# A change to a kernel

A Trainium2 kernel in raw Bass. Each change is traced through the code before it is run; then its result is given, and at the end why.

## The inputs

From the reference program:

~~~python
D_MODEL = 1024
BATCH = 1
SEQ = 512
DEPTH = 2
GRID_W = 64
CTX_LEN = 256
EPS = 1e-6
F_MIN = 1e-6
A_HEAD_DIM = 128
A_HEADS = D_MODEL // (2 * A_HEAD_DIM)
A_WIDTH = A_HEADS * A_HEAD_DIM
HGRN_CHUNK = 64
B_GROUPS = 4
B_WIDTH = D_MODEL - A_WIDTH
B_GROUP_DIM = B_WIDTH // B_GROUPS
B_CHUNK = 128
EV_IN = 5 * A_WIDTH + 2 * B_WIDTH
C_WIDTH = D_MODEL // 4
C_GROUPS = 4
C_GROUP_DIM = C_WIDTH // C_GROUPS
MLA_V_DIM = 128
MLA_HEADS = (D_MODEL - C_WIDTH) // MLA_V_DIM
MLA_NOPE = 128
MLA_ROPE = 64
MLA_QK = MLA_NOPE + MLA_ROPE
Q_LORA = 384
KV_LORA = 256
OD_IN = C_WIDTH + Q_LORA + KV_LORA + MLA_ROPE
ROPE_THETA = 10000.0
ATTN_BLOCK = 128
D_FF = 2816
CONV_W = 3
HEAD_DIM = 64
MIX_WIDTH = D_MODEL
A_HEADS_2 = MIX_WIDTH // 2 // HEAD_DIM
A_PATTERNS = ((128, 1), (512, 4), (2048, 16))
B_HEADS = MIX_WIDTH // 2 // (2 * HEAD_DIM)
C_HEADS = MIX_WIDTH // HEAD_DIM
C_KV_HEADS = C_HEADS // 4
C_HALF_WINDOW = 128
Q_BLOCK = 128
A_WIDTH_2 = A_HEADS_2 * HEAD_DIM
def setup_inputs(seed=0):
    out = dict(first_inputs(seed))
    for name, value in second_inputs(seed + 1).items():
        if name != "x":
            out[name + "_2"] = value
    return out
def setup_inputs(seed=0):
    import zlib
    import numpy as np
    out = dict(_drawn_inputs(seed))
    spreads = {}
    factors = {'ctx': 6.542,
     'norm_mix_w': 7.765,
     'norm_ffn_w': 6.514,
     'ev_onorm_w': 8.0,
     'ev_vnorm_w': 8.0,
     'ev_bs': 3.59,
     'od_qa_norm_w': 8.0,
     'od_w_qb': 2.852,
     'od_kva_norm_w': 8.0,
     'od_q_norm_w': 8.0,
     'od_k_norm_w': 8.0,
     'ffn_conv_b': 8.0,
     'ada_b_2': 4.487,
     'norm_g_2': 5.438,
     'diff_lq1_2': 8.0,
     'diff_lk1_2': 8.0,
     'diff_lq2_2': 8.0,
     'diff_lk2_2': 8.0,
     'diff_subln_g_2': 8.0,
     'c_sink_2': 5.434}
    for name, (base, spread) in spreads.items():
        noise = np.random.default_rng([zlib.crc32(name.encode()), seed]).standard_normal(out[name].shape)
        drawn = base * np.exp(spread * noise) if base else spread * noise
        out[name] = jnp.asarray(drawn.astype(out[name].dtype))
    for name, factor in factors.items():
        out[name] = (out[name] * factor).astype(out[name].dtype)
    return out
~~~

## The kernel

This version passes the check below. Parts that the changes do not touch are left out, as marked.

~~~python
from contextlib import ExitStack
import itertools
import numpy as np
import concourse.bass as bass
from concourse import mybir
F32 = mybir.dt.float32
F32R = mybir.dt.float32r
U32 = mybir.dt.uint32
ALU = mybir.AluOpType
ACT = mybir.ActivationFunctionType
AX = mybir.AxisListType
P = 128
D = 1024
# ... lines 14 to 16 left out
T = S + CTX
SEGS = [(0, S), (S, CTX)]
FF = 2816
FT = FF // P
# ... lines 21 to 29 left out
LQ, LK, LD = NL, NL + 1, NL + 2
SCORE_SUMS = 3
FINEST, WIDER, LEAVES = range(SCORE_SUMS)
# ... lines 33 to 39 stand in the diff
    fg=KT, lb=8, onorm=1, cw0=3 * FT, cw1=3 * FT, cb0=FT, cb1=FT, qa=3, kva=2, qn=1, qp=1, kn=1, kp=1,
    subln=1, lam=4 * 64, sink=16,
)
def offsets(table):
    at, out = 0, {}
    for name, n in table.items():
        out[name] = (at, at + n)
        at += n
# ... lines 48 to 59 stand in the diff
    win0=(10, D), win1=(10, D), wmlp=(8, D), wout0=(8, D), up0=(2 * FT, D), down0=(FT, D), winM=(8, D), qb=(9, 3 * P), kvb=(6, 4 * P), woutM=(8, D),
    up1=(2 * FT, D), down1=(FT, D), winE=(32, D), woutE=(8, D), winC=(20, D), woutC=(8, D),
)
# ... lines 63 to 67 left out
B5 = tuple(range(5))
V_RUNS = dict(
    win0=((6, 2, 4, 256, 12, 6),), win1=((6, 2, 4, 256, 12, 6),), wmlp=((2, 2, 4, 256, 4, 6), (4, 2, 4, 256, 7, 6)),
    winE=((8, 4, 2, 512, 8, 4), (20, 4, 2, 512, 20, 4)), winC=((10, 2, 4, 256, 10, 4),),
)
LAST_SUM = dict(
    win0=lambda k: 2 * k + 1 if k < 6 else 14 + 2 * (k - 7), win1=lambda k: 2 * k + 1 if k < 6 else 14 + 2 * (k - 7),
    wmlp=lambda k: (1, 3, 6, 6, 9, 9, 11, 13)[k], wout0=lambda k: 2 * k + 1, winM=lambda k: k if k < 5 else 2 * k - 4, qb=lambda k: k, kvb=lambda k: 7 * (k // 2) + (6 if k % 2 else 3),
# ... lines 76 to 83 stand in the diff
    fa=(4, (0, 1, 2, 3)), ropeq=(3, (0, 1, 2)), fb=(2, (3, 4)),
    mS=(24, (0, 2)), mT=(24, (4,)), mV=(6, (6,)), mL=(6, (7,)), woutM=(8, B8),
    n3=(2, (6, 7)), n3d=(2, (4, 5)), up1=(44, (0, 1, 2, 3)), down1=(8, B8),
# ... lines 87 to 110 left out
NORM_STAGES = [x for x in SUMS if x in ("n0", "ro0", "ro1", "n1", "n2", "nlat", "nqk", "n3", "n4", "nB", "n5", "n6")]
ADDED = ("n0", "n1", "n3", "n5", "n6")
LAST_APART = ADDED[1:]
PAIRED = (("n2", 0), ("n4", 0))
BATCHED = dict(ro0=(range(4),), ro1=(range(4),), nlat=(range(1), range(1, 5)), nqk=(range(9), range(9, 21)), nB=(range(4),))
RS_COLS = 48
PARTED = dict(n0=0, n1=2, n2=4, n3=6, n4=7, n5=8)
DEFERRED = dict(n2="winM", n3="up1", n4="winE", n5="winC")
U_HALF = S // 2 + 2
U_SIZE = KT * 2 * U_HALF
PAIRS = dict(a=4, b=4, c=8)
PAIRS_BEFORE = dict(a=0, b=4, c=8)
UNITS_BEFORE = dict(a=0, b=16, c=32)
# ... lines 124 to 126 left out
        self.eng, self.sem, self.n = eng, sem, 0
# ... lines 128 to 143 left out
def two_blocks(nc, dram, out):
    with ExitStack() as ctx:
        def sb(name, *shape):
            return ctx.enter_context(nc.sbuf_tensor(name, [P, *shape], F32))
        def sem(name):
            return ctx.enter_context(nc.semaphore(name))
        ps = ctx.enter_context(nc.psum_tensor("ps", [P, 8, 512], F32))
        const, vecs = sb("const", CONST_N + CONST_SPARE), sb("vecs", VECS_N)
# ... lines 152 to 154 left out
        mod = sb("mod", 2, 48, 2)
# ... lines 156 to 158 left out
        cs = sb("cs", KT, 40)
# ... lines 160 to 167 left out
        ARENA = 27292
# ... lines 169 to 189 left out
        IN_ROW = parts("in_parts_row", ARENA_AT + ARENA - 3 * ADA_COLS - 4, 3, CTX)
# ... lines 191 to 211 left out
        def C(name):
            a, b = CONST_AT[name]
            return const[:, a:b]
        def V(name, k=None):
            a, b = VECS_AT[name]
            return vecs[:, a:b] if k is None else vecs[:, a + k:a + k + 1]
        def carve(*shapes, at=0):
            views = []
            for shape in shapes:
                n = int(np.prod(shape))
                v = arena[:, at:at + n]
                if len(shape) > 1:
                    names = [f"d{i}" for i in range(len(shape))]
                    v = v.rearrange(f"p ({' '.join(names)}) -> p {' '.join(names)}",
                                    **dict(zip(names[1:], shape[1:])))
# ... lines 227 to 238 left out
        ident = C("ident")
        masks = C("masks").rearrange("p (l n) -> p l n", n=P)
        bank_full = [sem(f"bank_full{b}") for b in B8]
        bank_free = [sem(f"bank_free{b}") for b in B8]
# ... lines 243 to 248 stand in the diff
        r_ready = sem("r_ready")
        t_ready = sem("t_ready")
# ... lines 251 to 256 left out
        ada_early = [sem(f"ada_early{u}") for u in range(2 * FIRST_MODS)]
        ada_full = [sem(f"ada_full{c}") for c in range(ADA_SLOTS)]
        ada_half, ada_sums = sem("ada_half"), sem("ada_sums")
        ada_row = sem("ada_row")
# ... lines 261 to 271 left out
        def bank_ap(stage, k):
            return ps[:, bank_use(stage, k)[0], :]
        def open_bank(eng, stage, k, loops=0):
# ... lines 275 to 277 left out
            return ps[:, b, :]
        def sums_done(ins, stage, k):
            ins.then_inc(bank_full[bank_use(stage, k)[0]], 1)
        def await_sums(eng, stage, k, loops=0):
            b, used = bank_use(stage, k, loops)
            eng.wait_ge(bank_full[b], used + 1)
            return ps[:, b, :]
        def taken(ins, stage, k):
            ins.then_inc(bank_free[bank_use(stage, k)[0]], 1)
# ... lines 287 to 296 left out
        def load_split(eng, stage, k, row, pairs=0):
            p, used = split_use(stage, k, pairs)
            if not (isinstance(used, int) and used == 0):
                eng.wait_ge(raw_spent[p], used)
            L = SPLIT[stage][1]
            eng.dma_start(RAW[p][:, 0:L], dram[stage][row]).then_inc(raw_full[p], 16)
# ... lines 303 to 340 left out
        def split_hi(stage, k, pairs=0, spent=None):
# ... lines 342 to 348 left out
            nc.scalar.activation(WH[p][:, 0:L], RAW[p][:, 0:L], ACT.Copy).then_inc(w_hi, 1)
# ... lines 350 to 376 left out
        def await_square_used(eng, u):
# ... lines 378 to 382 left out
            else:
                eng.wait_ge(sq_used, sum(not (last_square(*x) or first_of_pair(*x)) for x in places()[:u + 1]))
# ... lines 385 to 439 left out
        def mean(pe, stage, k, some=None):
# ... lines 441 to 443 left out
            ones = C("ones64")[:, 0:P:64] if g == 2 else C("ones")[:, 0:1]
# ... lines 445 to 566 left out
        def u_high(norm, tiles_):
            srcs, _, gains = ITEMS[norm][0][0:3]
            for k in tiles_:
                if k == 0:
                    nc.scalar.activation(UNS[norm][0][:, :, 0, S // 2:U_HALF], u_shifts(norm), ACT.Copy).then_inc(u_hi, 1)
# ... lines 572 to 586 left out
        def unscaled_sums(pe, norm, x, between):
# ... lines 588 to 590 left out
            for k in range(KT):
                if x == 0:
                    pe.wait_ge(u_lo, u_base(norm) + k + 2)
                cols = slice(k * P, (k + 1) * P)
# ... lines 595 to 647 left out
        def split_features(pe, stage, c, sums, g, kt, width, src, segs, ready=None, loops=0, pairs=0):
            wh, wl = await_parts(pe, stage, c, pairs)
            for i, s in enumerate(segs):
                bank = open_bank(pe, sums, g + i, loops)
                n = SEGS[s][1]
                for k in range(kt):
# ... lines 654 to 656 left out
                    cols = slice(k * width, k * width + P)
# ... lines 658 to 662 left out
        def split_tokens(pe, stage, c, sums, g, kt, width, m0, src, groups):
            wh, wl = await_parts(pe, stage, c)
            for group in groups:
                bank = open_bank(pe, sums, g)
                for j, t in enumerate(group):
                    for k in range(kt):
                        hi, lo = src(t, k)
                        cols = slice(k * width + m0, k * width + m0 + P)
# ... lines 671 to 677 left out
        def split_values(pe, stage, c, src):
# ... lines 679 to 681 left out
            for t in range(tiles_):
# ... lines 683 to 686 left out
                for k in range(per):
                    hi, lo = src(t, per * place + k)
                    cols = slice(k * width, (k + 1) * width)
# ... lines 690 to 733 left out
        def part_high(x, s, some=range(KT)):
            for k in some:
                nc.scalar.activation(in_part(x, s, k, 0), H[s][:, k, :], ACT.Copy).then_inc(part_hi, 1)
# ... lines 737 to 742 left out
        ADA_EARLY, = carve((2 * FIRST_MODS, 4, ADA_COLS))
        ADA_ROW, = carve((3, ADA_COLS), at=ARENA - 3 * ADA_COLS)
        ADA = [tiles(XB, 4 * ADA_COLS * c, 4, ADA_COLS) for c in range(ADA_SLOTS)]
        at = CONST_AT["masks"][0]
        LATE_W = [const[:, at + x * D:at + (x + 1) * D] for x in range(2)]
        assert at + 2 * D <= CONST_N + CONST_SPARE
# ... lines 749 to 751 left out
        LATE_SUM = cs[:, 0, 0:LATER_PER]
# ... lines 753 to 777 left out
        mlp_u = sem("mlp_u")
        mlp_tab = sem("mlp_tab")
# ... lines 780 to 786 stand in the diff
            return 2 * n - 1 if n else 0
# ... lines 788 to 795 stand in the diff
            v = ap.rearrange("p h c n -> p (h c n)").rearrange("p (g y e) -> p g y e", y=2 * m // LEAF, e=LEAF)
            return v[:, :, m // LEAF:, :] if second else v[:, :, 0:m // LEAF, :]
        def edges(w, l, m, second):
            v = EDGE[:, w, l, :, :].rearrange("p h x -> p (h x)").rearrange("p (g y) -> p g y", y=2 * m // LEAF)
            v = v[:, :, m // LEAF:] if second else v[:, :, 0:m // LEAF]
            return v.unsqueeze(3).to_broadcast([*v.shape, LEAF])
        def half(ap, m, second):
# ... lines 803 to 809 left out
        def readout_items(r):
            return [([Y[:, 2 * r + j, a:a + n]], (C("ones"), P), [V("onorm", 0)], [Y[:, 2 * r + j, a:a + n]], None)
# ... lines 812 to 814 left out
        def lat_items():
            q = [M_QL[:, k, :] for k in range(3)]
            items = [(q, (C("ones"), 3 * P), [V("qa", k) for k in range(3)], q, None)]
            for s in range(2):
                kv = [seg_of(M_KV, k, s) for k in range(2)]
                items.append((kv, (C("ones"), 2 * P), [V("kva", k) for k in range(2)], kv, None))
            for s in range(2):
                pe_ = [seg_of(M_PE, 0, s)]
                items.append((pe_, (C("ones64"), 64), [V("kp", 0)], pe_, None))
            return items
        def qk_items():
            heads = [(M_QN[:, h, :], C("ones"), P, V("qn", 0)) for h in range(6)]
            heads += [(M_QP[:, j, :], C("ones64"), 64, V("qp", 0)) for j in range(3)]
            heads += [(seg_of(M_KN, h, s), C("ones"), P, V("kn", 0)) for h in range(6) for s in range(2)]
            return [([x], (o, w), [g], [x], None) for x, o, w, g in heads]
        def subln_items():
            return [([HL[:, 4 + h, :]], (C("ones"), P), [small[:, 6:7]], [HL[:, 4 + h, :]], None) for h in range(4)]
        def final_items():
            return [([XL[:, k, :] for k in range(KT)], (C("ones"), D), [V("fg", k) for k in range(KT)],
# ... lines 834 to 841 left out
        DOWN_BEFORE = dict(down0=0, down1=RUN - 1)
# ... lines 843 to 898 left out
        def await_values(eng, kind, u):
            p, i = divmod(u, 4)
            if i == 3:
                await_sums(eng, kind + "V", p)
# ... lines 903 to 908 left out
        def column(tile, kind, u, x):
            p, i = divmod(u, 4)
            return tile[:, (PAIRS_BEFORE[kind] + p) % 2, i, x:x + 1]
        ITEMS = dict(
            n0=modulated(0, 0, (0, 1), "n0"), ro0=readout_items(0), ro1=readout_items(1), n1=modulated(0, 1, (0, 1), "n1"),
# ... lines 914 to 941 left out
                    scale(stage, k)
        block = ctx.enter_context(nc.Block())
# ... lines 944 to 961 stand in the diff
            load_mods(range(2))
            for k in range(4, 10):
                load_split(sp, "win0", k, k)
# ... lines 965 to 981 stand in the diff
            sp.dma_start(XL, dram["xl"]).then_inc(x_in, 16)
            sp.dma_start(XC, dram["xc"]).then_inc(x_in, 16)
            for k in range(4, 8):
                load_split(sp, "wmlp", k, k)
            def late_vector(to, x):
                sp.dma_start(to, dram["late_c"][x]).then_inc(late_c, 16)
            def late_pair(stage, q):
                first, _ = LATER[stage]
                m = LATER_PER * first + 2 * q
                for x in range(2):
                    if not (isinstance(q, int) and m == 0):
                        sp.wait_ge(late_used, m + (x - 1))
                    sp.dma_start(LATE_W[x], dram["late_w"][m + x]).then_inc(late_full[x], 16)
            def load_up(stage):
                n, pairs, lag = SPLIT[stage][0], 2 * LATER[stage][1], 3 if stage == "up0" else 7
                for k in range(lag + 1):
                    load_split(sp, stage, k, k)
# ... lines 999 to 1009 left out
                if stage == "up0":
                    last = (lag + pairs) // 2
                    with sp.Fori(first, last) as i:
                        for k in range(2):
                            load_split(sp, stage, k, i * 2 + k, i)
                            late_pair(stage, i * 2 + (k - lag))
                    load_split(sp, stage, 0, 2 * last, last)
                    late_pair(stage, pairs - 1)
                    load_split(sp, stage, 1, 2 * last + 1, last)
                    last += 1
                else:
                    last = first + pairs - 1
                    with sp.Fori(first, last) as i:
                        for k in range(2):
                            load_split(sp, stage, k, i * 2 + k, i)
                        late_pair(stage, i + (1 - first))
                if last < n // 2:
                    with sp.Fori(last, n // 2) as i:
                        for k in range(2):
                            load_split(sp, stage, k, i * 2 + k, i)
# ... lines 1030 to 1038 left out
            for stage, (n, _) in SPLIT.items():
# ... lines 1040 to 1045 left out
                if stage == "woutM":
                    for k in range(2):
                        load_split(sp, stage, k, k)
# ... lines 1049 to 1052 left out
                if stage == "winE":
                    with sp.Fori(0, 4) as i:
                        for k in range(2):
                            load_split(sp, stage, k, i * 2 + k, i)
# ... lines 1057 to 1059 left out
                with sp.Fori(first // 2, n // 2) as i:
                    for k in range(2):
                        load_split(sp, stage, k, i * 2 + k, i)
                if n % 2:
                    load_split(sp, stage, n - 1, n - 1)
                if stage == "winM":
                    await_all_taken(sp, "down0")
                    await_sums(sp, "winM", 1)
                    for name, to in (("cos", M_COS), ("sin", M_SIN)):
                        sp.dma_start(to, dram[name]).then_inc(m_tab, 16)
                    for name, to in (("cc", M_CC), ("dft", M_DFT)):
                        sp.dma_start(to, dram[name]).then_inc(m_dft, 16)
                if stage == "winE":
                    for k in range(2):
                        load_split(sp, "woutE", k, k)
# ... lines 1075 to 1077 left out
                if stage == "winC":
                    for k in range(2):
                        load_split(sp, "woutC", k, k)
# ... lines 1081 to 1086 left out
        def _(pe):
            def mod_sums(g):
                if g:
                    pe.wait_ge(ada_row, g)
                for half in range(2):
                    u = 2 * g + half
                    v = u - 2 * FIRST_MODS
                    if v < 0:
                        pe.wait_ge(ada_early[u], 16)
                        w = ADA_EARLY[:, u, :, :]
# ... lines 1097 to 1111 stand in the diff
            pe.wait_ge(const_in, 32)
            pe.wait_ge(cs_ready, 3)
            for g in range(FIRST_MODS):
# ... lines 1115 to 1117 left out
                for k in range(2):
                    if g == 3:
                        mean(pe, "n0", k)
                    if g == 4:
                        spread(pe, "n0", k)
            mod_turn(FIRST_MODS - 1)
            def first_chunks(x, stage):
                for s in range(2):
                    for c in range(2):
                        split_features(pe, stage, c, stage, 2 * c + s, KT, P, in_parts(x), (s,),
                                       ready=None if c else in_there(pe, x) if x else h_there(pe, "n0"))
# ... lines 1129 to 1139 left out
            def hgrn(r):
                SS, SK, SU = (f"{x}{r}" for x in ("hgS", "hgK", "hgU"))
                if r == 0:
                    first_chunks(0, "win0")
                for c in range(2, 10):
                    win_chunk(r, c)
                def scores(n):
# ... lines 1147 to 1172 left out
                    for h in range(2):
                        for c in range(2):
                            ins = nc.tensor.transpose(bank[:, h, c, :], WK[:, w, LD, h, c, :], ident)
# ... lines 1176 to 1200 left out
                    sums_done(ins, SU, 2 * n + 1)
                for n in range(7):
# ... lines 1203 to 1215 stand in the diff
            hgrn(0)
            hgrn(1)
            for c in range(2, 8):
                mlp_chunk(c)
            pe.wait_ge(ada_row, len(MODS))
# ... lines 1221 to 1234 left out
            def ffn(l, segs, norm, after):
# ... lines 1236 to 1250 left out
                for x in range(2):
                    def hidden(c, pairs, start, stop):
# ... lines 1253 to 1256 left out
                        for s in segs:
                            a, n = SEGS[s]
                            per = S // n
                            for m in range(KT // 2):
# ... lines 1261 to 1264 left out
                                for j in range(2):
                                    hi, lo = (g[:, j, a:a + n] for g in hidden_parts(l, x, c))
                                    cols = slice(S * j + m * P, S * j + (m + 1) * P)
                                    MM = nc.tensor.matmul
                                    MM(to, wh[:, cols], hi, start=start and m % per == 0 and j == 0, stop=False,
# ... lines 1270 to 1284 left out
            def project_both():
                parted_ = lambda s, k: tuple(y_part(k, x)[:, SEGS[s][0]:sum(SEGS[s])] for x in range(2))
                for half in range(2):
                    for c in range(2):
                        wh, wl = await_parts(pe, "wout0", c)
                        for s, (a, n) in enumerate(SEGS):
                            bank = bank_ap("wout0", 2 * c + s) if half else open_bank(pe, "wout0", 2 * c + s)
                            for k in range(KT // 2 * half, KT // 2 * (half + 1)):
# ... lines 1293 to 1295 left out
                                cols = slice(k * P, (k + 1) * P)
# ... lines 1297 to 1337 left out
            sums_done(nc.tensor.matmul(bank[:, :], C("rot"), M_PE[:, 0, 0:S], start=True, stop=True), "ropek", 0)
            for h in range(6):
                wh, wl = await_parts(pe, "kvb", h)
                MM = nc.tensor.matmul
                if h % 2 == 0:
                    for j in range(2):
                        for s, (_, n) in enumerate(SEGS):
                            bank = open_bank(pe, "kvb", key_sum(h + j, s))[:, 0:n]
                            for k in range(2):
                                hi, lo = seg_of(KVH, k, s), seg_of(KVL, k, s)
                                cols = slice((2 * k + j) * P, (2 * k + j + 1) * P)
# ... lines 1349 to 1352 left out
                else:
                    for t in range(6):
# ... lines 1355 to 1357 left out
                        for k in range(2):
                            hi, lo = (x[:, k, t * P:(t + 1) * P] for x in (KVH, KVL))
                            cols = slice(2 * k * P, 2 * (k + 1) * P)
# ... lines 1361 to 1382 left out
                sums_done(nc.tensor.matmul(bank[:, :], C("rot"), M_QP[:, j, :], start=True, stop=True), "ropeq", j)
# ... lines 1384 to 1459 left out
            def attention(kind):
# ... lines 1461 to 1484 left out
                def values(u):
# ... lines 1486 to 1491 left out
                    for j, t in enumerate(kts):
                        for x in sets:
                            half = slice(0, P) if kind == "b" else slice(64 * x, 64 * x + 64)
# ... lines 1495 to 1501 left out
                def norms(p):
# ... lines 1503 to 1505 left out
                    for i in range(4):
                        for x in range(1 if kind == "b" else 2):
                            half = slice(0, P) if kind == "b" else slice(64 * x, 64 * x + 64)
# ... lines 1509 to 1522 left out
            def half_sums(c):
                x, first = divmod(c, 3)
                wh, wl = await_parts(pe, "woutE", c)
                for m in range(2):
                    bank = bank_ap("woutE", 2 * first + m) if x else open_bank(pe, "woutE", 2 * first + m)
                    for k in range(KT // 2):
# ... lines 1529 to 1532 left out
                        cols = slice((KT // 2 * m + k) * P, (KT // 2 * m + k + 1) * P)
# ... lines 1534 to 1536 left out
                        MM(bank[:, :], wh[:, cols], hi, start=begin, stop=False, skip_group_check=True)
                        MM(bank[:, :], wh[:, cols], lo, start=False, stop=False, skip_group_check=True)
                        ins = MM(bank[:, :], wl[:, cols], hi, start=False, stop=end, skip_group_check=True)
# ... lines 1540 to 1567 left out
        def _(act):
            A = nc.scalar.activation
            act.wait_ge(const_in, 32)
            act.wait_ge(cs_ready, 1)
            A(cs[:, :, 8], V("c"), ACT.Silu).then_inc(cs_ready, 1)
            A(cs[:, :, 9], V("cc"), ACT.Silu).then_inc(cs_ready, 1)
            act.wait_ge(lb_step, 3)
            A(small[:, 72:80], small[:, 72:80], ACT.Exp)
# ... lines 1576 to 1582 stand in the diff
                square("n0", k, j)
                if k and j in (2, 4, 6):
                    mod_row(j // 2 - 1)
            mod_row(3)
            for k in range(2):
                root("n0", k)
            mod_row(4)
            mod_row(5)
            for k in range(2):
                split_hi("win0", k)
            for k in range(2):
                shift_high("n0", k)
            def y_high(y, to, n):
                for k in range(KT):
                    A(to[:, k, :], y[:, k, 0:n], ACT.Copy).then_inc(y_hi, 1)
            def hgrn(r):
                win, SS, SK, SU = (f"{x}{r}" for x in ("win", "hgS", "hgK", "hgU"))
                if r:
                    act.wait_ge(hg_diff, 12)
                for c, i in ((0, 0), (1, 0), (0, 1), (1, 1), (2, 0), (2, 1), (3, 0), (3, 1)):
                    (d, j), (a, n), g = divmod(c, 2), SEGS[i], 2 * c + i
# ... lines 1604 to 1607 left out
                if r == 0:
                    for s in range(2):
                        shift_even("n0", s)
# ... lines 1611 to 1622 left out
                def turned_keys(n):
                    if n >= 2:
                        await_sums(act, SU, 2 * (n - 2))
                    elif r:
                        await_sums(act, "hgU0", 2 * (n + 4))
                    bank = await_sums(act, SK, keys_sum(n))
                    taken(A(KD[:, n % 2, :, :, :].rearrange("p h c n -> p (h c n)"), bank[:, :], ACT.Copy), SK, keys_sum(n))
                def exps(n, x):
# ... lines 1631 to 1652 left out
                    elif r:
                        await_sums(act, "hgU0", 2 * (n + 3) + 1)
# ... lines 1655 to 1660 left out
                following = "wmlp" if r else "win1"
                for n in range(7):
                    g = step_mods(r, n)
                    if n < 6:
                        turned_keys(n)
                    if n == 6:
                        await_sums(act, SU, 11)
                        if r == 0:
# ... lines 1669 to 1675 stand in the diff
                    if n == 4:
                        for k in range(2):
# ... lines 1678 to 1680 left out
                        part_high(r + 1, 0, range(4))
                    if n == 5:
# ... lines 1683 to 1689 stand in the diff
                load_table(ROOT)
                for k in range(4):
# ... lines 1692 to 1714 left out
            for k in range(KT // 2):
                A(y_part(k, 0), Y[:, k, :], ACT.Copy).then_inc(y_hi, 1)
# ... lines 1717 to 1728 left out
            def ffn(l, segs, after):
                up, down = f"up{l}", f"down{l}"
                ns = len(segs)
                width = sum(SEGS[s][1] for s in segs)
                def gate_pair(c, i, ahead_=True):
# ... lines 1734 to 1738 left out
                    if c and isinstance(i, int) and i == FT // 2 - 1:
                        A(hidden_parts(l, 0, 0)[0], inner_pair(0, width), ACT.Copy).then_inc(g_hi, 1)
# ... lines 1741 to 1758 left out
                for x in range(2):
                    def g_high(c, i=0):
                        A(hidden_parts(l, x, c)[0], inner_pair(c, width, i), ACT.Copy).then_inc(g_hi, 1)
# ... lines 1762 to 1778 left out
            for k in range(KT // 2, KT):
                act.wait_ge(y_ready, k - KT // 2 + 1)
                A(y_part(k, 0), Y[:, k, :], ACT.Copy).then_inc(y_hi, 1)
# ... lines 1782 to 1822 left out
            for g, to in enumerate(dst):
# ... lines 1824 to 1841 left out
                if g == 8:
                    for k in range(3):
# ... lines 1844 to 1847 left out
                        A(QLH[:, k, :], M_QL[:, k, :], ACT.Copy).then_inc(lat_hi, 1)
# ... lines 1849 to 1851 left out
            for g in range(9):
                if g == 4:
                    for s in range(2):
                        await_taken(act, *spread_sum("nlat", 1 + s))
                    A(KVH, M_KV, ACT.Copy).then_inc(lat_hi, 1)
# ... lines 1857 to 1876 left out
            def part_keys(first, last):
                for what, x in M_PARTED[first:last]:
# ... lines 1879 to 1888 left out
                    if what == "t":
                        A(high[0], whole, ACT.Copy)
                        A(high[1][64:128, :], whole[64:128, :], ACT.Copy).then_inc(qk_hi, 1)
                    else:
                        A(high, whole, ACT.Copy).then_inc(qk_hi, 1)
# ... lines 1894 to 1941 left out
            def attention(kind):
                n = 4 * PAIRS[kind]
                for u in range(n + 2):
# ... lines 1945 to 1958 left out
                    if kind == "b" and 6 <= u < 10:
                        if u == 6:
                            await_taken(act, "aL", 3)
                        A(YH[:, u - 6, :], HL[:, u - 6, :], ACT.Copy).then_inc(y_hi, 1)
# ... lines 1963 to 1976 left out
            for k in range(KT // 2, KT):
                act.wait_ge(y_ready, k + 1)
                A(YH[:, k, :], HL[:, k, :], ACT.Copy).then_inc(y_hi, 1)
# ... lines 1980 to 2004 left out
        def _(pool):
            TT = nc.gpsimd.tensor_tensor
            def differences(r, n, between=None):
# ... lines 2008 to 2011 left out
                elif r:
                    await_sums(pool, "hgS0", score_sum(n + 4, LEAVES))
# ... lines 2014 to 2020 left out
                TT(wk(w, LQ).rearrange("p h (x e) -> p h x e", e=LEAF), by_leaf,
                   mids.to_broadcast([P, 2, CTX // LEAF, LEAF]), ALU.subtract).then_inc(hg_diff, 1)
# ... lines 2023 to 2052 left out
            for name, to in (("vnw", VNW), ("bsb", BSB), ("wst", WST)):
                pool.dma_start(to, dram[name]).then_inc(mlp_tab, 16)
# ... lines 2055 to 2057 left out
            for stage, (n, _) in SPLIT.items():
# ... lines 2059 to 2081 left out
                if stage == "kvb":
# ... lines 2083 to 2085 left out
                    for c in range(2, 6):
                        for k in QK_MEANS[c - 2]:
                            if k >= 9:
                                await_taken(pool, "kvb", key_sum(*divmod(k - 9, 2)))
                            pool_square("nqk", k, 0)
                        split_lo(stage, c)
                    for k in range(11, 21):
                        await_taken(pool, "kvb", key_sum(*divmod(k - 9, 2)))
# ... lines 2094 to 2127 left out
        def _(dve):
            step = Step(dve, dve_step)
            TT, TS, STT = nc.vector.tensor_tensor, nc.vector.tensor_scalar, nc.vector.scalar_tensor_tensor
            nc.vector.memset(cs[:, :, :], 0.0).then_inc(cs_ready, 1)
            dve.wait_ge(const_in, 32)
            step.mark(nc.vector.memset(small[:, 0:1], EPS))
            TT(small[:, 72:80], V("lb"), V("lb"), ALU.subtract).then_inc(lb_step, 1)
            lam = V("lam").rearrange("p (a n) -> p a n", a=4)
# ... lines 2136 to 2138 left out
            step.mark(TS(small[:, 6:7], V("subln", 0), 1.0 - LAM_INIT, None, ALU.mult))
            dve.wait_ge(lam_sem, 1)
            step.link(nc.vector.reciprocal(small[:, 80:88], small[:, 72:80]))
            step.link(TT(small[:, 72:80], small[:, 72:80], small[:, 80:88], ALU.mult))
            step.link(TT(small[:, 56:64], small[:, 72:80], small[:, 72:80], ALU.subtract))
            step.mark(TS(small[:, 64:72], small[:, 56:64], -1.0, 1.0, ALU.mult, ALU.add))
# ... lines 2145 to 2153 stand in the diff
                for t in range(2):
                    dve.wait_ge(late_full[t], group * 32 + (16 * half + 16))
                    nc.vector.tensor_tensor_reduce(LATE_W[t], LATE_W[t], vectors[x + t], 1.0, 0.0, ALU.mult, ALU.add,
                                                   LATE_SUM[:, x + t:x + t + 1]).then_inc(late_used, 1)
                if half:
                    dve.wait_ge(late_used, group * 4 + 4)
            def late_first(i, c):
                m, ab = mod.rearrange("p l k v -> p (l k v)"), VECS_AT["ab1"][0]
# ... lines 2162 to 2170 left out
            def gains(l, which):
                o, n = 24 * which + 8, 1 if l and which else 2
                step.mark(STT(gain[:, 2 * l + which, :, 0:n], mod[:, l, o:o + 8, 0:n], 1.0,
                              V(("nm", "nf")[which] + str(l)).unsqueeze(2).to_broadcast([P, KT, n]), ALU.add, ALU.mult))
            for k, j in squared("n0"):
                if j:
                    add_square("n0", k, j)
                if k and j in (4, 6):
                    mod_column(j // 2 - 2)
            for k in range(2):
                invert("n0", k)
            for g in range(2, FIRST_MODS):
                mod_column(g)
            await_all_taken(dve, "adaT")
            gains(0, 0)
            step.settle()
            for k in range(2):
                scale_parted("n0", k)
            touched = set()
            def hgrn(r):
                win, SS, SK, SU = (f"{x}{r}" for x in ("win", "hgS", "hgK", "hgU"))
                for d in range(2):
# ... lines 2193 to 2201 left out
                    step.settle()
                    step.link(TS(b[:, :, :], b[:, :, :], F_MIN, None, ALU.max))
# ... lines 2204 to 2209 stand in the diff
                        if d:
                            x, keep = x[:, ::-1], keep[:, ::-1]
# ... lines 2212 to 2236 left out
                def mask_scores(n):
                    d, w = STEPS[n][0], n % 2
                    acc = ACC[:, w, :, :, :].rearrange("p h c n -> p (h c) n")
                    for x in range(SCORE_SUMS):
                        u = score_sum(n, x)
                        bank = await_sums(dve, SS, u).rearrange("p (g n) -> p g n", n=P)
                        m = masks[:, SCORE_SUMS * d + x:SCORE_SUMS * d + x + 1, :].to_broadcast([P, 4, P])
# ... lines 2244 to 2286 left out
                for n in range(6):
# ... lines 2288 to 2291 left out
                        results(n - 1)
                    states(n)
# ... lines 2294 to 2299 stand in the diff
                TT(Y[:, 2 * r:2 * r + 2, :], Y[:, 2 * r:2 * r + 2, :], A_g[:, :, :], ALU.mult).then_inc(hg_round, 1)
            hgrn(0)
            hgrn(1)
            await_taken(dve, *turn_sums(len(MODS) - 1))
# ... lines 2304 to 2323 left out
            for q in range(4):
                for i, (a, n) in enumerate(SEGS):
                    g = 2 * q + i
                    bank = await_sums(dve, "sv", g)
                    b = BSB[:, q:q + 1, :].to_broadcast([P, n // P, P])
# ... lines 2329 to 2350 left out
            def ffn(l, segs, after):
                up, down = f"up{l}", f"down{l}"
                ns = len(segs)
                inner, width = G.rearrange("p k n -> p (k n)"), sum(SEGS[s][1] for s in segs)
# ... lines 2355 to 2362 left out
                def gate_pair(c, i, unscaled=False, early=None, later=None):
                        g = 2 * ns * c
                        for x, s in enumerate(segs):
# ... lines 2366 to 2372 left out
                            TS(FA[:, c, a:a + n], bank[:, 0:n], cw[:, bass.ds(i * 2 + (FT + c), 1)],
                               V(f"cb{l}")[:, bass.ds(i * 2 + c, 1)], ALU.mult, ALU.add).then_inc(ffn_tap[c], 1)
# ... lines 2375 to 2427 left out
                dve.wait_ge(late_mod, sum(LATER[up]))
# ... lines 2429 to 2562 left out
            def attention(kind, gates):
# ... lines 2564 to 2589 left out
                def turned(u):
# ... lines 2591 to 2597 left out
                def sinks(p):
                    await_taken(dve, kind + "S", 8 * p + 7)
                    TT(SKX[:, p % 2, :, :], NM[:, p % 2, :, :],
                       V("sink")[:, 2 * p:2 * p + 2].unsqueeze(1).to_broadcast([P, 4, 2]), ALU.add).then_inc(e_sink, 1)
# ... lines 2602 to 2610 left out
                def gated(p):
                    bank = await_sums(dve, kind + "V", p)
# ... lines 2613 to 2619 left out
                    await_taken(dve, kind + "V", p)
# ... lines 2621 to 2665 left out
def shape_tables():
    f = np.float32
    i = np.arange(P)
    const = np.zeros((P, CONST_N), f)
# ... lines 2670 to 2675 left out
    rot = np.zeros((P, P), f)
# ... lines 2677 to 2715 left out
    return {k: np.ascontiguousarray(v, dtype=f) for k, v in dict(
        const=const, cos=np.cos(ang), sin=np.sin(ang), cc=cc, dft=dft, bias_a=bias_a, bias_b=bias_b,
# ... lines 2718 to 2789 left out
def kernel(**inputs):
# ... lines 2791 to 2794 left out
    dram = {k: nc.dram_tensor(k + "_dram", v.shape, F32, kind="ExternalInput").ap() for k, v in arrays.items()}
# ... lines 2796 to 2800 left out
~~~

## The check

Each version is built for the chip and then run in the instruction-level simulator with its race detector on. The run must end, and the outputs must be finite and agree with the reference within bounds. A version can fail by a data race, a semaphore race, a deadlock, NaN or inf, wrong values, a read of memory that it has not written, or a refusal by the build. The simulator fills memory that was never written with NaN and refuses most reads of bytes that still belong to an earlier tile.

## Change 1, to the kernel above

~~~diff
--- before.py
+++ after.py
@@ -33,7 +33,7 @@
 SCORE_ORDER = (LEAVES, FINEST, WIDER)
 LAM_INIT = 0.8 - 0.6
 WINDOW = 128
-CONST = dict(ident=P, ones=P, ones64=P, rot=P, masks=2 * SCORE_SUMS * P, scan=T + 1, pick=12)
+CONST = dict(ident=P, ones=P, ones64=P, rot=P, pick=12, masks=2 * SCORE_SUMS * P, scan=T + 1)
 CONST_SPARE = 512
 VECS = dict(
     c=KT, cc=KT, ab0=48, ab1=48, ab2=24, ab3=24, nm0=KT, nm1=KT, nf0=KT, nf1=KT, ng0=KT, ng1=KT,
@@ -48,12 +48,12 @@
     return out, at
 CONST_AT, CONST_N = offsets(CONST)
 VECS_AT, VECS_N = offsets(VECS)
-MODS = [3 * c for c in range(16)]
+MODS = [*range(0, 18, 3), *range(16, 46, 3), 45]
 ADA_COLS = 3 * P
 FIRST_MODS = 6
 ADA_SLOTS = 4
 ADA_BANK = 7
-ROUND_MODS = (len(MODS) - FIRST_MODS) // 2
+ROUND_MODS = (6, 5)
 LATER = dict(up0=(0, 20), up1=(20, 8))
 LATER_PER, LATER_FIRST = 4, 16
 SPLIT = dict(
@@ -76,8 +76,8 @@
     woutM=lambda k: k, winE=lambda k: k, woutE=lambda k: 2 * (k - 3) + 1 if k < 6 else k, winC=lambda k: k, woutC=lambda k: k,
 )
 SUMS = dict(
-    adaT=(FIRST_MODS, (4, 5)), n0=(4, (0, 1, 2, 3)), win0=(19, B5), hgS0=(6 * SCORE_SUMS, (0, 1, 2, 3)), hgK0=(11, (5,)), hgU0=(12, (4, 6)), ro0=(5, (5, 6)),
-    win1=(19, B5), hgS1=(6 * SCORE_SUMS, (0, 1, 2, 3)), hgK1=(11, (5,)), hgU1=(12, (4, 6)), ro1=(5, (5, 6)),
+    adaT=(FIRST_MODS, (4, 5)), n0=(4, (0, 1, 2, 3)), win0=(19, B5), hgS0=(6 * SCORE_SUMS, (0, 1, 2, 3)), hgK0=(6 + ROUND_MODS[0], (5,)), hgU0=(12, (4, 6)), ro0=(5, (5, 6)),
+    win1=(19, B5), hgS1=(6 * SCORE_SUMS, (0, 1, 2, 3)), hgK1=(6 + ROUND_MODS[1], (5,)), hgU1=(12, (4, 6)), ro1=(5, (5, 6)),
     wmlp=(14, B5), sv=(8, B8), wout0=(16, B8),
     n1=(4, B8), up0=(88, B8), down0=(12, B8),
     n2=(4, (5, 6)), n2d=(2, (7, 4)), winM=(11, B5), nlat=(7, (5, 6, 7)), qb=(9, B8), ropek=(1, (7,)), kvb=(21, B5), nqkM=(2, (5,)), nqk=(21, (6, 7)),
@@ -243,6 +243,7 @@
         part_hi, part_lo = sem("part_hi"), sem("part_lo")
         act_step, dve_step, pool_step = sem("act_step"), sem("dve_step"), sem("pool_step")
         const_in = sem("const_in")
+        tables_in = sem("tables_in")
         mods_ready = sem("mods_ready")
         cs_ready = sem("cs_ready")
         sq_ready, sq_used, sq_pair = sem("sq_ready"), sem("sq_used"), sem("sq_pair")
@@ -780,7 +781,9 @@
         y_ready = sem("y_ready")
         STEPS = hgrn_steps()
         def step_mods(r, n):
-            return FIRST_MODS + ROUND_MODS * r + n
+            return FIRST_MODS + sum(ROUND_MODS[:r]) + n
+        def tiles_of(g):
+            return 1 if g == FIRST_MODS - 1 else 3
         def score_sum(n, x):
             return SCORE_SUMS * n + SCORE_ORDER.index(x)
         def keys_sum(n):
@@ -788,8 +791,9 @@
         def turn_sums(g):
             if g < FIRST_MODS:
                 return "adaT", g
-            r, n = divmod(g - FIRST_MODS, ROUND_MODS)
-            return f"hgK{r}", 2 * (n + 1)
+            r = int(g >= step_mods(1, 0))
+            n = g - step_mods(r, 0)
+            return f"hgK{r}", 2 * (n + 1) if n < 5 else 11
         EDGE = const[:, CONST_N:CONST_N + CONST_SPARE].rearrange("p (w l h x) -> p w l h x", w=2, l=NL, h=2)
         assert EDGE.shape[-1] == CTX // LEAF
         def leaves(ap, m, second):
@@ -944,18 +948,23 @@
         @block.sync
         def _(sp):
             sp.dma_start(vecs[:, :], dram["vecs"]).then_inc(const_in, 16)
-            sp.dma_start(const[:, 0:CONST_N], dram["const"]).then_inc(const_in, 16)
+            tables_at = CONST_AT["masks"][0]
+            sp.dma_start(const[:, 0:tables_at], dram["const"][:, 0:tables_at]).then_inc(const_in, 16)
             sp.dma_start(XL, dram["xl"]).then_inc(x_in, 16)
             sp.dma_start(XC, dram["xc"]).then_inc(x_in, 16)
             for u in range(2 * FIRST_MODS):
-                sp.dma_start(ADA_EARLY[:, u, :, :], dram["ada"][u]).then_inc(ada_early[u], 16)
+                n = tiles_of(u // 2) * P
+                sp.dma_start(ADA_EARLY[:, u, :, 0:n], dram["ada"][u][:, :, 0:n]).then_inc(ada_early[u], 16)
             def load_mods(chunks):
                 for v in chunks:
                     if v >= ADA_SLOTS:
                         g, half = divmod(2 * FIRST_MODS + v - ADA_SLOTS, 2)
                         sp.wait_ge(ada_sums if half else ada_half, g + 1)
                     sp.dma_start(ADA[v % ADA_SLOTS], dram["ada"][2 * FIRST_MODS + v]).then_inc(ada_full[v % ADA_SLOTS], 16)
-            for k in range(4):
+            for k in range(2):
+                load_split(sp, "win0", k, k)
+            sp.dma_start(const[:, tables_at:CONST_N], dram["const"][:, tables_at:]).then_inc(tables_in, 16)
+            for k in range(2, 4):
                 load_split(sp, "win0", k, k)
             for k in range(2):
                 await_taken(sp, *spread_sum("n0", k))
@@ -965,17 +974,16 @@
             for k in range(2):
                 load_split(sp, "win1", k, k)
             await_sums(sp, "win0", 18)
-            load_mods(range(2, 2 * ROUND_MODS))
+            load_mods(range(2, 2 * ROUND_MODS[0]))
             for k in range(2, 4):
                 load_split(sp, "win1", k, k)
-            load_mods(range(2 * ROUND_MODS + 2, 2 * ROUND_MODS + 4))
+            load_mods(range(2 * ROUND_MODS[0], 2 * ROUND_MODS[0] + 2))
             for k in range(4, 10):
                 load_split(sp, "win1", k, k)
             for k in range(2):
                 load_split(sp, "wmlp", k, k)
             await_sums(sp, "win1", 18)
-            load_mods(range(2 * ROUND_MODS, 2 * ROUND_MODS + 2))
-            load_mods(range(2 * ROUND_MODS + 4, 4 * ROUND_MODS))
+            load_mods(range(2 * ROUND_MODS[0] + 2, 2 * sum(ROUND_MODS)))
             for k in range(2, 4):
                 load_split(sp, "wmlp", k, k)
             sp.wait_ge(ada_sums, len(MODS))
@@ -1097,15 +1105,16 @@
                     else:
                         pe.wait_ge(ada_full[v % ADA_SLOTS], 16 * (v // ADA_SLOTS + 1))
                         w = ADA[v % ADA_SLOTS]
+                    cols = tiles_of(g) * P
                     for j in range(4):
-                        ins = nc.tensor.matmul(ps[32 * j:32 * j + 32, ADA_BANK, 0:ADA_COLS],
-                                               cs[:, 4 * half + j, 8:40], w[:, j, :], start=(half == 0), stop=(half == 1),
+                        ins = nc.tensor.matmul(ps[32 * j:32 * j + 32, ADA_BANK, 0:cols],
+                                               cs[:, 4 * half + j, 8:40], w[:, j, 0:cols], start=(half == 0), stop=(half == 1),
                                                skip_group_check=True)
                     ins.then_inc(ada_sums if half else ada_half, 1)
             def mod_turn(g):
                 bank = open_bank(pe, *turn_sums(g))
                 pe.wait_ge(ada_row, g + 1)
-                for i in range(3):
+                for i in range(tiles_of(g)):
                     ins = nc.tensor.matmul(bank[:, 4 * i:4 * i + 4], ADA_ROW[:, g % 3, i * P:(i + 1) * P],
                                            C("pick")[:, 0:4], start=True, stop=True)
                 sums_done(ins, *turn_sums(g))
@@ -1203,13 +1212,13 @@
                     g = step_mods(r, n)
                     if n < 6:
                         scores(n)
-                    if n < ROUND_MODS:
+                    if n < ROUND_MODS[r]:
                         mod_sums(g)
                     if n:
                         outputs(n - 1)
                     if n < 6:
                         updates(n)
-                    if 1 <= n <= ROUND_MODS:
+                    if 1 <= n <= ROUND_MODS[r]:
                         mod_turn(g - 1)
                 first_chunks(r + 1, "wmlp" if r else "win1")
                 means(pe, f"ro{r}")
@@ -1576,7 +1585,8 @@
             A(small[:, 3:5], small[:, 1:3], ACT.Exp).then_inc(lam_sem, 1)
             def mod_row(g):
                 act.wait_ge(ada_sums, g + 1)
-                A(ADA_ROW[:, g % 3, :], ps[:, ADA_BANK, 0:ADA_COLS], ACT.Copy).then_inc(ada_row, 1)
+                cols = tiles_of(g) * P
+                A(ADA_ROW[:, g % 3, 0:cols], ps[:, ADA_BANK, 0:cols], ACT.Copy).then_inc(ada_row, 1)
             act.wait_ge(x_in, 32)
             load_table(ROOT)
             for k, j in squared("n0"):
@@ -1669,7 +1679,7 @@
                             part_high(1, 0, range(5, KT))
                     if n < 4:
                         exps(n + 2, 0)
-                    if n < ROUND_MODS:
+                    if n < ROUND_MODS[r]:
                         mod_row(g)
                     if n < 4:
                         exps(n + 2, 1)
@@ -1683,7 +1693,7 @@
                         await_sums(act, SS, score_sum(5, WIDER))
                         await_sums(act, SU, 10)
                         part_high(r + 1, 0, range(4, KT) if r else range(4, 5))
-                await_sums(act, *turn_sums(step_mods(r, ROUND_MODS - 1)))
+                await_sums(act, *turn_sums(step_mods(r, ROUND_MODS[r] - 1)))
                 part_high(r + 1, 1)
                 A(A_g[:, :, :], A_g[:, :, :], ACT.Silu).then_inc(hg_g, 1)
                 await_taken(act, SU, 11)
@@ -2145,9 +2155,9 @@
             step.link(TT(small[:, 5:6], small[:, 4:5], small[:, 3:4], ALU.subtract))
             step.link(TS(small[:, 5:6], small[:, 5:6], -LAM_INIT, None, ALU.add))
             def mod_column(g):
-                k = MODS[g]
-                turned = await_sums(dve, *turn_sums(g))[:, 0:12].rearrange("p (i v) -> p i v", v=4)
-                taken(TT(mod[:, 0, k:k + 3, :], turned[:, :, 0:2], V("ab0")[:, k:k + 3].unsqueeze(2).to_broadcast([P, 3, 2]),
+                k, n = MODS[g], tiles_of(g)
+                turned = await_sums(dve, *turn_sums(g))[:, 0:4 * n].rearrange("p (i v) -> p i v", v=4)
+                taken(TT(mod[:, 0, k:k + n, :], turned[:, :, 0:2], V("ab0")[:, k:k + n].unsqueeze(2).to_broadcast([P, n, 2]),
                          ALU.add), *turn_sums(g))
             def late_sums(group, half, vectors):
                 x = 2 * half
@@ -2204,6 +2214,7 @@
                     TS(k[:, :, :], b[:, :, :], -1.0, 1.0, ALU.mult, ALU.add).then_inc(hg_f, 1)
                 for d in range(2):
                     dve.wait_ge(hg_ln, 2 * r + d + 1)
+                    dve.wait_ge(tables_in, 16)
                     for j in range(2):
                         x = A_b[d][:, j, :]
                         keep = C("scan")[:, 0:T] if d == 0 else C("scan")[:, 1:T + 1]
@@ -2294,6 +2305,8 @@
                     if n:
                         mod_column(step_mods(r, n - 1))
                 results(5)
+                if ROUND_MODS[r] == 6:
+                    mod_column(step_mods(r, 5))
                 scales(f"ro{r}")
                 await_all_taken(dve, f"ro{r}")
                 dve.wait_ge(hg_g, r + 1)
~~~

### Trace

1. Hunks in order.
- `CONST` moves `pick` before `masks`.
- `MODS` and `ROUND_MODS` become 17 groups, 6 early, then 6 and 5.
- `SUMS` sizes `hgK0` and `hgK1` (bank 5).
- New semaphore `tables_in`.
- `step_mods`, new `tiles_of`, `turn_sums`.
- SP: the `const` load is split in two, early ada loads are narrowed, and `load_mods` ranges change over the slots of XB.
- PE: `cols` in `mod_sums`, `tiles_of` in `mod_turn`, per-round loop bounds.
- ACT: `mod_row` width and bounds, and the wait before `part_high(r + 1, 1)`.
- DVE: `mod_column` width, a wait on `tables_in`, and an added `mod_column(step_mods(r, 5))`.

2. Const layout. ident 0, ones 128, ones64 256, rot 384, pick 512..524, masks 524..1292, scan 1292..2061, since T is 768. `assert at + 2 * D <= CONST_N + CONST_SPARE`: 524+2048=2572 against 2061+512=2573, so it holds by one column. Before, `LATE_W` covered pick (2049..2061); now it starts after it. EDGE still starts at 2061. Element starts are fp32 aligned.

3. Are masks or scan read before the second DMA lands? `const_in` still gets 16+16, so `wait_ge(const_in, 32)` covers vecs and columns 0..524: ident, ones, ones64, rot and pick. Scan is read by DVE after `dve.wait_ge(tables_in, 16)`; `mask_scores` is later on the same DVE queue. The DMA raises the semaphore by its full 16 only once data has landed (the Trainium skill's DMA page), so this wait is real. The printed Pool and ACT lines read neither table. The late overwrite at 524 comes long after those reads; some of its gating lines are left out.

4. Coverage. `range(0,18,3)` gives 0,3,6,9,12,15; `range(16,46,3)` gives 16,19,...,43; then 45. That is 6+10+1=17. Group 5 has one tile, 15; group 6 takes 16..18; group 15 takes 43..45; group 16 takes 45..47. Every tile 0..47 is written. `gains(0, 0)` reads `mod[:, l, 8:16]`, so tile 15 suffices early; shifts are 0..7. Host packing of `ada` is left out and nothing is claimed of it.

5. Is tile 45's double write unordered? Both writes are DVE, with equal values. Group 15 is hgK1 sum 8, group 16 is sum 10. PE opens bank 5 for sum 9 only after sum 8 is taken, and for sum 10 after 9. The second write awaits sum 10, so the first has completed.

6. Narrow group 5. u=10,11: n=128, destination `[P,4,128]`; `mod_sums` reads `w[:, j, 0:cols]` with cols=128, so no unwritten column is read. The PSUM output is four 32-partition strips of bank 7, columns 0..128; `mod_row` copies exactly those; `mod_turn` runs i=0 only and fills columns 0..4; `mod_column` reads `[:, 0:4]` as i=1, v=4. Every width agrees. The four strips write different quadrants, so each start clears only its own written bits.

7. Bank 5 sequence, r=0. PE n=0: key sum 0. n=1: key 1, turn 2. n=2: key 3, turn 4. n=5: key 9, turn 10. n=6: turn 11. Total 12, equal to 6+6. `turn_sums(11)`: g >= 12 is false, r=0, n=5, giving 11. Round 1: g=12..16, turns 2,4,6,8,10, total 11. `ro0` then follows in bank 5 after sum 11 is taken.

8. Can the added turn deadlock? PE n=6: `outputs(5)` raises hgU 11, then `mod_turn(11)` needs hgK0 sum 10 taken (DVE n=5) and `ada_row` at 12 (ACT n=5). DVE `results(5)` needs outputs(5), then `mod_column(11)` takes sum 11. ACT after its loop awaits sum 11, then writes the second segment's parts. PE reaches `first_chunks` only after issuing the turn. No cycle.

9. ADA_ROW reuse. Row g%3: `mod_row(11)` writes row 2, last used by group 8; its turn precedes `mod_sums(11)` on PE. `IN_ROW` overlays part of these rows; `part_high(1, 1)` follows the wait on turn 11, after all three row reads. Round 1's `mod_row(12)` waits `ada_sums` 13, which PE raises after the win1 chunks have been read.

10. ADA slots. v=2..11 after win0 18. v=10: divmod(18,2)=(9,0), wait ada_half 10; slot 2 last held v=6, group 9 half 0, correct. v=11 waits ada_sums 10. v=12: group 10, ada_half 11; slot 0 held v=8, group 10. v=13 likewise. v=14: ada_half 12, slot 2 held v=10, group 11. v=21: divmod(29,2)=(14,1), ada_sums 15; slot 1 held v=17, group 14. The `ada_full` count for v=12 is 16*4, and slot 0 has loads 0,4,8,12. Everything lands in order. Final `sp.wait_ge(ada_sums, len(MODS))` is 17, met.

11. Why were slots 2,3 held back until win sum 18? Presumably they overlay input parts. Formerly their last round-0 read was group 9 at n=3; now group 11 reads them at n=5. Which parts may overwrite them earlier? ACT at n=4 runs `part_high(r + 1, 0, range(4))` after `mod_row(10)`, which proves only group 10. At n=5, k=4 waits SU 10; PE issues `mod_sums(11)` before `updates(5)`, and matmuls complete in program order, so that part is safe. k=5..7 wait SU 11, also safe. Only k=0..3 are exposed, if their parts lie in XB columns 3072..6144. Slots 2,3 hold 3072 floats. The placement and the waits at n=4 are left out, so this stays unproven either way.

12. Round 1 parts for x=2. Group 16 is read from slots 0,1 at n=4; ACT's `mod_row(16)` waits ada_sums 17, so all slots are spent before `part_high(2, 0, range(4))`. That order holds whatever the layout.

13. The final wait `turn_sums(len(MODS) - 1)` gives hgK1 sum 10; its taker is `mod_column(16)` at DVE n=5, r=1. The earlier columns are covered by the bank chain, including group 11, whose bank must be freed before round 1 opens it.

14. Weighing: the counts, widths and bank orders agree. The riskiest new access is the v=10,11 load and read in slots 2,3 during round 0. The printed lines order it against k=4..7 through SU 10 and SU 11, with `part_high(1, 0, range(5, KT))` as the closing line; k=0..3 rest on an unseen placement. No certain fault was found. The forecast is a pass, with a data race on those slots as the chief alternative.

Verdict before the run: it passes the check (chance of passing: 72 in 100).

### Result

The version passed the check. It also gave the right result on a Trainium2 chip.

## Why change 1 passed

A near version failed with a semaphore race:

~~~text
SemaphoreRace: SP (I-70) increments semaphore 121:const_in from 32 to 48 and is not ordered after Activation (I-11191)'s wait for it >= 32, which can be met by SP (I-52) (incremented it to 16), SP (I-53) (incremented it to 32) and also by SP (I-53) (incremented it to 32) and this update: on hardware the wait may pass after either.
~~~

From that version to this one:

~~~diff
--- before.py
+++ after.py
@@ -244,4 +244,5 @@
         act_step, dve_step, pool_step = sem("act_step"), sem("dve_step"), sem("pool_step")
         const_in = sem("const_in")
+        tables_in = sem("tables_in")
         mods_ready = sem("mods_ready")
         cs_ready = sem("cs_ready")
@@ -963,5 +964,5 @@
             for k in range(2):
                 load_split(sp, "win0", k, k)
-            sp.dma_start(const[:, tables_at:CONST_N], dram["const"][:, tables_at:]).then_inc(const_in, 16)
+            sp.dma_start(const[:, tables_at:CONST_N], dram["const"][:, tables_at:]).then_inc(tables_in, 16)
             for k in range(2, 4):
                 load_split(sp, "win0", k, k)
@@ -2214,5 +2215,5 @@
                 for d in range(2):
                     dve.wait_ge(hg_ln, 2 * r + d + 1)
-                    dve.wait_ge(const_in, 48)
+                    dve.wait_ge(tables_in, 16)
                     for j in range(2):
                         x = A_b[d][:, j, :]
~~~

The easiest break is the split of the `const` load into two DMAs. The second one, `const[:, tables_at:CONST_N]`, is issued after the x and ada loads with no wait on `const_in`. In this version it increments `tables_in`. So `const_in` receives only 16 for `vecs` and 16 for columns 0..524, and `wait_ge(const_in, 32)` needs both in full. Masks (524..1292) and scan (1292..2061) are first read on DVE, after `dve.wait_ge(tables_in, 16)`.

The near version put the third increment on `const_in` and waited for 48. Its message names exactly that: SP (I-70) raises 32 to 48 unordered with Activation (I-11191)'s wait for 32. The waits for 32 could then be filled partly by the third DMA.

The deciding rule is in the message: such a wait must not be reachable through a later increment that is ordered neither after the wait nor after the increments the wait counted. The DMA skill page gives the hardware reason: engines finish independently, so DMAs in flight that share one semaphore can fill each other's count. An early pass there could read `vecs` or the identity before it landed. A chip run of the near version: not run.

The trace in hindsight. Step 3 decided it: it counts `const_in` as "16+16" and finds the scan wait on `tables_in`. It does not ask what a third increment on `const_in` would do to the waits for 32, so the reason for the separate semaphore is reached only in part. Recounted and right: 2572 against 2573, 17 groups, 12 and 11 sums in bank 5, and the slot waits for v=10 to 21. Step 11 rests on left-out placement and waits ("Presumably they overlay"). The simulator pass settles its k=0..3 doubt for the checker; the chip run shows only a right result, not that the order always holds. Step 4 left the host packing of `ada` open, and the right values settle it.

To carry over. When one DMA load is split and the later part is issued without a wait, give that part its own semaphore, or check that no wait for the earlier parts' total can be met by its increments.
